# Last output tile: the root-mean-square of the final quarter, with the partial sum of squares carried through a PSUM column into the Square accumulation, across Pool, Vector, Scalar and Tensor engines

A Trainium2 kernel in raw Bass, reviewed for correctness before it was run.

## The reference

~~~python
import jax
import jax.numpy as jnp
from jax import lax
import numpy as np
D_MODEL = 1024
BATCH = 1
SEQ = 512
DEPTH = 1
MIX_WIDTH = D_MODEL
ATT_WIDTH = MIX_WIDTH // 2
ATT_HEAD_DIM = 64
ATT_HEADS = ATT_WIDTH // ATT_HEAD_DIM
ROT_DIM = ATT_HEAD_DIM // 4
ROPE_THETA = 500000.0
MOBA_BLOCK = 256
MOBA_TOPK = 3
Q_CHUNK = 128
MLSTM_WIDTH = MIX_WIDTH - ATT_WIDTH
MLSTM_HEADS = 4
MLSTM_HEAD_DIM = MLSTM_WIDTH // MLSTM_HEADS
MLSTM_CHUNK = 64
CONV_WIDTH = 4
NORM_EPS = 1e-6
IN_SPLITS = (ATT_WIDTH,) * 4 + (MLSTM_WIDTH,) * 5 + (MLSTM_HEADS,) * 2
kernel_name = 'hybrid_moba_mlstm_block'
def rms_norm(x, g):
    xf = x.astype(jnp.float32)
    xf = xf * lax.rsqrt(jnp.mean(xf * xf, axis=-1, keepdims=True) + NORM_EPS)
    return xf.astype(x.dtype) * g
def split_columns(proj):
    idx = []
    acc = 0
    for s in IN_SPLITS[:-1]:
        acc += s
        idx.append(acc)
    return jnp.split(proj, idx, axis=-1)
def partial_rope(x, pos):
    half = ROT_DIM // 2
    inv_freq = jnp.power(ROPE_THETA, -jnp.arange(half, dtype=jnp.float32) * 2.0 / ROT_DIM)
    ang = pos.astype(jnp.float32)[:, None] * inv_freq[None, :]
    cos = jnp.cos(ang)[None, :, None, :].astype(x.dtype)
    sin = jnp.sin(ang)[None, :, None, :].astype(x.dtype)
    x1 = x[..., :half]
    x2 = x[..., half:ROT_DIM]
    return jnp.concatenate([x1 * cos - x2 * sin, x2 * cos + x1 * sin, x[..., ROT_DIM:]], axis=-1)
def causal_depthwise_conv(u, w, b):
    K = w.shape[0]
    S = u.shape[1]
    up = jnp.pad(u, ((0, 0), (K - 1, 0), (0, 0)))
    out = b
    for j in range(K):
        out = out + w[j] * up[:, j:j + S]
    return out
def moba_attention(q, k, v):
    B, S, H, dh = q.shape
    s_pad = -(-S // MOBA_BLOCK) * MOBA_BLOCK
    padw = ((0, 0), (0, s_pad - S), (0, 0), (0, 0))
    q = jnp.pad(q, padw) * (dh ** -0.5)
    k = jnp.pad(k, padw)
    v = jnp.pad(v, padw)
    nb = s_pad // MOBA_BLOCK
    nqc = s_pad // Q_CHUNK
    topk = min(MOBA_TOPK, nb)
    qc_per_block = MOBA_BLOCK // Q_CHUNK
    kb = k.reshape(B, nb, MOBA_BLOCK, H, dh).transpose(0, 3, 1, 2, 4)
    vb = v.reshape(B, nb, MOBA_BLOCK, H, dh).transpose(0, 3, 1, 2, 4)
    kmean = jnp.mean(kb.astype(jnp.float32), axis=3).astype(q.dtype)
    q_chunks = q.reshape(B, nqc, Q_CHUNK, H, dh).transpose(0, 1, 3, 2, 4).reshape(B * nqc, H, Q_CHUNK, dh)
    b_idx = jnp.repeat(jnp.arange(B, dtype=jnp.int32), nqc)
    c_idx = jnp.tile(jnp.arange(nqc, dtype=jnp.int32), B)
    h_ix = jnp.arange(H)[:, None, None]
    blk_ids = jnp.arange(nb)
    def one_chunk(args):
        q_c, b, c = args
        cur = c // qc_per_block
        k_b = kb[b]
        v_b = vb[b]
        gate = jnp.einsum('hqd,hnd->hqn', q_c, kmean[b]).astype(jnp.float32)
        gate = jnp.where(blk_ids < cur, gate, -jnp.inf)
        _, idx = lax.top_k(gate, topk)
        valid = idx < cur
        k_sel = k_b[h_ix, idx]
        v_sel = v_b[h_ix, idx]
        s_sel = jnp.einsum('hqd,hqjld->hqjl', q_c, k_sel).astype(jnp.float32)
        s_sel = jnp.where(valid[..., None], s_sel, -jnp.inf).reshape(H, Q_CHUNK, topk * MOBA_BLOCK)
        k_own = lax.dynamic_index_in_dim(k_b, cur, axis=1, keepdims=False)
        v_own = lax.dynamic_index_in_dim(v_b, cur, axis=1, keepdims=False)
        s_own = jnp.einsum('hqd,hld->hql', q_c, k_own).astype(jnp.float32)
        q_pos = c * Q_CHUNK + jnp.arange(Q_CHUNK)
        k_pos = cur * MOBA_BLOCK + jnp.arange(MOBA_BLOCK)
        s_own = jnp.where(k_pos[None, :] <= q_pos[:, None], s_own, -jnp.inf)
        p = jax.nn.softmax(jnp.concatenate([s_sel, s_own], axis=-1), axis=-1).astype(q_c.dtype)
        p_sel = p[..., :topk * MOBA_BLOCK].reshape(H, Q_CHUNK, topk, MOBA_BLOCK)
        p_own = p[..., topk * MOBA_BLOCK:]
        return (jnp.einsum('hqjl,hqjld->hqd', p_sel, v_sel)
                + jnp.einsum('hql,hld->hqd', p_own, v_own))
    out = lax.map(one_chunk, (q_chunks, b_idx, c_idx))
    out = out.reshape(B, nqc, H, Q_CHUNK, dh).transpose(0, 1, 3, 2, 4).reshape(B, s_pad, H * dh)
    return out[:, :S]
def mlstm_chunkwise(q, k, v, ig, fg):
    B, H, S, d = q.shape
    L = MLSTM_CHUNK
    nc = S // L
    q, k, v = (t.astype(jnp.float32) for t in (q, k, v))
    ig = ig.astype(jnp.float32)
    lf = jax.nn.log_sigmoid(fg.astype(jnp.float32))
    to_chunks = lambda t: jnp.moveaxis(t.reshape(B, H, nc, L, *t.shape[3:]), 2, 0)
    xs = (to_chunks(q), to_chunks(k), to_chunks(v), to_chunks(ig), to_chunks(lf))
    causal = jnp.tril(jnp.ones((L, L), dtype=bool))
    def step(carry, inp):
        C, n, m = carry
        qc, kc, vc, ic, fc = inp
        bcum = jnp.cumsum(fc, axis=-1)
        D = jnp.where(causal, bcum[..., :, None] - bcum[..., None, :] + ic[..., None, :], -jnp.inf)
        inter = bcum + m[..., None]
        m_t = jnp.maximum(inter, jnp.max(D, axis=-1))
        w_inter = jnp.exp(inter - m_t)
        s = jnp.einsum('bhtd,bhsd->bhts', qc, kc) * jnp.exp(D - m_t[..., None])
        num = (w_inter[..., None] * jnp.einsum('bhvd,bhtd->bhtv', C, qc)
               + jnp.einsum('bhts,bhsv->bhtv', s, vc))
        nq = w_inter * jnp.einsum('bhd,bhtd->bht', n, qc) + jnp.sum(s, axis=-1)
        h = num / jnp.maximum(jnp.abs(nq), jnp.exp(-m_t))[..., None]
        b_last = bcum[..., -1]
        g = b_last[..., None] - bcum + ic
        m_new = jnp.maximum(b_last + m, jnp.max(g, axis=-1))
        decay = jnp.exp(b_last + m - m_new)
        w = jnp.exp(g - m_new[..., None])
        C = decay[..., None, None] * C + jnp.einsum('bhs,bhsv,bhsd->bhvd', w, vc, kc)
        n = decay[..., None] * n + jnp.einsum('bhs,bhsd->bhd', w, kc)
        return (C, n, m_new), h
    init = (jnp.zeros((B, H, d, d), jnp.float32), jnp.zeros((B, H, d), jnp.float32),
            jnp.zeros((B, H), jnp.float32))
    _, hs = lax.scan(step, init, xs)
    return jnp.moveaxis(hs, 0, 2).reshape(B, H, S, d)
def setup_inputs(seed: int = 0) -> dict:
    key = jax.random.key(seed)
    ks = jax.random.split(key, 12)
    f32 = jnp.float32
    nrm = lambda k, shape: jax.random.normal(k, shape, f32)
    in_cols = sum(IN_SPLITS)
    return {
        'x': nrm(ks[0], (BATCH, SEQ, D_MODEL)),
        'pre_norm_g': 1.0 + 0.05 * nrm(ks[1], (DEPTH, D_MODEL)),
        'w_in': nrm(ks[2], (DEPTH, D_MODEL, in_cols)) * D_MODEL ** -0.5,
        'mlstm_i_bias': 0.1 * nrm(ks[3], (DEPTH, MLSTM_HEADS)),
        'mlstm_f_bias': jnp.linspace(3.0, 6.0, MLSTM_HEADS, dtype=f32)[None, :] + 0.01 * nrm(ks[4], (DEPTH, MLSTM_HEADS)),
        'conv_w': nrm(ks[5], (DEPTH, CONV_WIDTH, 2 * MLSTM_WIDTH)) * CONV_WIDTH ** -0.5,
        'conv_b': 0.01 * nrm(ks[6], (DEPTH, 2 * MLSTM_WIDTH)),
        'attn_out_g': 1.0 + 0.05 * nrm(ks[7], (DEPTH, ATT_WIDTH)),
        'mlstm_out_g': 1.0 + 0.05 * nrm(ks[8], (DEPTH, MLSTM_WIDTH)),
        'w_out': nrm(ks[9], (DEPTH, MIX_WIDTH, D_MODEL)) * MIX_WIDTH ** -0.5,
        'post_norm_g': 1.0 + 0.05 * nrm(ks[10], (DEPTH, D_MODEL)),
    }
def reference(x, pre_norm_g, w_in, mlstm_i_bias, mlstm_f_bias, conv_w, conv_b,
              attn_out_g, mlstm_out_g, w_out, post_norm_g):
    B, S, _ = x.shape
    pos = jnp.arange(S, dtype=jnp.int32)
    att_heads = lambda t: t.reshape(B, S, ATT_HEADS, ATT_HEAD_DIM)
    ml_heads = lambda t: t.reshape(B, S, MLSTM_HEADS, MLSTM_HEAD_DIM).transpose(0, 2, 1, 3)
    for l in range(DEPTH):
        h = rms_norm(x, pre_norm_g[l])
        proj = jnp.einsum('bsd,dc->bsc', h, w_in[l])
        aq, ak, av, az, mq, mk, mv, mo, mz, mi, mf = split_columns(proj)
        ya = moba_attention(partial_rope(att_heads(aq), pos), partial_rope(att_heads(ak), pos), att_heads(av))
        ya = rms_norm(ya, attn_out_g[l]) * jax.nn.silu(az)
        qk = jax.nn.silu(causal_depthwise_conv(jnp.concatenate([mq, mk], axis=-1), conv_w[l], conv_b[l]))
        mq_c, mk_c = jnp.split(qk, 2, axis=-1)
        hm = mlstm_chunkwise(ml_heads(mq_c), ml_heads(mk_c) * MLSTM_HEAD_DIM ** -0.5, ml_heads(mv),
                             (mi + mlstm_i_bias[l]).transpose(0, 2, 1),
                             (mf + mlstm_f_bias[l]).transpose(0, 2, 1))
        mu = jnp.mean(hm, axis=-1, keepdims=True)
        var = jnp.mean(jnp.square(hm - mu), axis=-1, keepdims=True)
        hm = (hm - mu) * lax.rsqrt(var + NORM_EPS)
        hm = hm.transpose(0, 2, 1, 3).reshape(B, S, MLSTM_WIDTH).astype(x.dtype) * mlstm_out_g[l]
        ym = jax.nn.sigmoid(mo) * hm * jax.nn.silu(mz)
        y = jnp.einsum('bsc,cd->bsd', jnp.concatenate([ya, ym], axis=-1), w_out[l])
        x = x + rms_norm(y, post_norm_g[l])
    return x
_drawn_inputs = setup_inputs
def setup_inputs(seed=0):
    import zlib
    import numpy as np
    out = dict(_drawn_inputs(seed))
    spreads = {}
    factors = {'mlstm_i_bias': 200.0, 'conv_b': 8.0, 'mlstm_out_g': 12.237, 'attn_out_g': 3.435}
    for name, (base, spread) in spreads.items():
        noise = np.random.default_rng([zlib.crc32(name.encode()), seed]).standard_normal(out[name].shape)
        drawn = base * np.exp(spread * noise) if base else spread * noise
        out[name] = jnp.asarray(drawn.astype(out[name].dtype))
    for name, factor in factors.items():
        out[name] = (out[name] * factor).astype(out[name].dtype)
    return out
~~~

## The kernel before

This version passed the check below.

Parts that the change does not touch are left out, as marked.

~~~python
from contextlib import ExitStack
import numpy as np
import concourse.bass as bass
from concourse import mybir
F32 = mybir.dt.float32
F32R = mybir.dt.float32r
ALU = mybir.AluOpType
ACT = mybir.ActivationFunctionType
P = 128
SEQ = 512
D = 1024
NT = SEQ // P
NK = D // P
AW = 512
AH, DH = 8, 64
MH, MD = 4, 128
MV = MD + 2
ROT = DH // 4
HALF = ROT // 2
KCONV = 4
EPS = 1e-6
FAR = -1e30
BIG = 3e38
Q_SCALE = DH ** -0.5
K_SCALE = MD ** -0.5
AQ, AK, AV, AZ, MQ, MK, MVC, MO, MZ, MG = (AW * i for i in range(10))
MIX_W = P - 8
MZ_W = AW - MIX_W
MIX = MG - MIX_W
SLOTS = [("in", "cols", k, MVC) for k in range(NK - 1)]
# ... lines 31 to 39 left out
S_MV, S_MIX, S_AZ, S_AK, S_AQ, S_AV, S_MZ, S_MO, S_OUT = 0, 7, 14, 26, 38, 50, 58, 66, 74
S_Q = (10, 22, 34, 46)
S_QK = S_Q[0]
NSLOT = len(SLOTS)
RAW = 4
RING = 8
AHEAD = 6
X_CHUNKS = ((0, 1), (1, 1), (2, 1), (3, 1), (4, 2), (6, 2))
X_OF = [c for c, (_k, _n) in enumerate(X_CHUNKS) for _ in range(_n)]
X_BEFORE = {0: 0, 1: 1, 2: 2, 3: 3, 4: 4, 5: 5}
WIDE_UNTIL = 4
HALF_SEQ = SEQ // 2
def x_parts(k):
    return k + 2
FIRST_ON_POOL = S_MO
# ... lines 55 to 60 left out
R_PRE, R_AG, R_MG, R_CB, R_CW, R_BIAS, R_END = 0, 8, 12, 16, 24, 56, 58
F_X = 0
F_E, F_PM, F_ACC, F_COS, F_SIN, F_U, F_END = 0, 1280, 2304, 3328, 3840, 4352, 5384
F_SM, F_P, F_YA, F_Y, F_REST = 0, 1024, 2048, 3072, 5120
R_MV, R_QK, R_P, R_KT, R_V, R_SIZE = 0, 4160, 6208, 8768, 12864, 16960
R_PT, R_OUT, R_QT = 0, 2048, 4608
P_AT = [0, 512, 896, 1152]
P_END = 1280
NU = NT * AH
UNITS = [("mv", t) for t in range(NT)]
# ... lines 71 to 73 left out
UNIT_SLOT = {("mv", 3): S_MIX + 3, ("az", 3): S_AZ + 8, ("ak", 3): S_AK + 8, ("av", 3): S_AV + 8, ("aq", 3): S_AQ + 8,
             ("mz", 3): S_MZ + 8, ("mo", 3): S_MO + 8}
UNIT_SLOT.update({("qk", n): S_Q[n // 2] + 2 * (n % 2) + 2 for n in range(2 * MH)})
ST_AT = [S_Q[h] + (10, 8, 8, 8)[h] for h in range(MH)]
PE_ST = {ST_AT[h] + j: (h, j) for h in range(MH) for j in range(NT)}
PE_PV = {ST_AT[h] + NT + t: (h, t) for h in range(MH) for t in range(NT)}
OUT_AT, BACK_AT = (S_AQ + 6, S_AV + 6), (S_AQ + 8, S_AV + 8)
LAST_SLOT = S_MO - 2
LAG_T, LAG_PV, LAG_FOLD, LAG_YT = 2, 3, 5, 6
N_WIDE = AH * (NT - 1)
FOURS_FROM = AH * (NT - 2)
EVENTS = {}
PRIORITY = ("mz", "mz_late", "z", "slot", "z_part", "part", "part_q", "ya_half", "ya", "ya_sq", "ya_ms",
# ... lines 87 to 95 left out
PARTS = {2: 3, 3: 3, 4: 3, 5: 3}
PART_AT = [s for s in range(2, 16) for _ in range(PARTS.get(s, 2))]
OUT_CUTS = {0: 5, 1: 6, 2: 7, 3: 8, 12: 17, 13: 17, 14: 19, 15: 20}
# ... lines 99 to 107 left out
TURNS = sorted([((9, 11, 15, 23)[_n], "ym", _n) for _n in range(NT)] + [
    (19, "ya", 0), (25, "ya", 1), (33, "ya", 2), (37, "ya", 3)])
TURN_BANK = 6
TURN_OF = {_turn[1:]: _n for _n, _turn in enumerate(TURNS)}
# ... lines 112 to 117 left out
OUT_ORDER = ((0, 0, _apart(16), 22), (0, 1, _apart(18), 24), (1, 0, _apart(24), 30), (1, 1, _apart(26), 32),
             (2, 0, [32, 32, 33, 33, 34, 34, 35, 35], 36), (2, 1, [35] * 4 + [36] * 4, 37),
             (3, 0, [37] * 4 + [38] * 4, 39), (3, 1, [37] * 4 + [39] * 4, 40))
OUT_OF = {_out[:2]: _n for _n, _out in enumerate(OUT_ORDER)}
# ... lines 122 to 145 left out
STEPS = max(EVENTS) + 1
# ... lines 147 to 160 left out
SHARED = _sharers()
# ... lines 162 to 182 left out
def build(nc, x, pre_g, w_in, i_bias, f_bias, conv_w, conv_b, attn_g, mlstm_g, w_out, post_g, rope, out):
    with ExitStack() as ctx:
        def sb(name, shape, dt=F32):
            return ctx.enter_context(nc.sbuf_tensor(name, shape, dt))
        def sem(name):
            return ctx.enter_context(nc.semaphore(name))
        xT_hi = sb("xT_hi", [P, NK, SEQ], F32R)
        xT_lo = sb("xT_lo", [P, NK, SEQ], F32R)
        w_raw = sb("w_raw", [P, RAW, AW])
        w_hi = sb("w_hi", [P, RING, AW], F32R)
        w_lo = sb("w_lo", [P, RING, AW], F32R)
        farena = sb("farena", [P, F_END])
        rarena = sb("rarena", [P, R_SIZE], F32R)
        silu_az = sb("silu_az", [P, NT, AW])
        gy = sb("gy", [P, 2, NT, AW])
        stage = sb("stage", [P, NT, AW])
        rbc = sb("rbc", [P, SEQ])
        gains = sb("gains", [P, AW])
        ones = nc.const_aps.tensor(1.0, [P, 1], mybir.dt.bfloat16)
        ident = sb("ident", [P, P])
# ... lines 203 to 207 left out
        pcol = sb("pcol", [P, R_END])
        wide = sb("wide", [P, 2 * AW], F32R)
        aT = sb("aT", [P, NT, 16])
        emt = sb("emt", [P, NT, MH])
# ... lines 212 to 214 left out
        rx_half = sb("rx_half", [P, NT])
        rx_fourth = sb("rx_fourth", [P, NT])
        mhalf = sb("mhalf", [P, NT])
        bns = sb("bns", [P, 2, 6])
        mva = sb("mva", [P, 2, 2])
        den = sb("den", [P, 2])
        num = sb("num", [P, 2, MV])
        y2 = num[:, :, 0:P]
        iden = sb("iden", [P, 2])
        vs1 = sb("vs1", [P, 2])
        vs2 = sb("vs2", [P, 2])
        vr = sb("vr", [P, 2])
        hsc = sb("hsc", [P, 2])
        mx = sb("mx", [P, NU])
        rsum = sb("rsum", [P, NU])
        rrec = sb("rrec", [P, NU])
        ssa = sb("ssa", [P, NT])
        msa = sb("msa", [P, NT])
        ra = sb("ra", [P, NT])
        ssy = sb("ssy", [P, 2 * NT])
        ssq = sb("ssq", [P, 2])
        msy = sb("msy", [P, NT])
        ry = sb("ry", [P, NT])
        bank = [ctx.enter_context(nc.psum_tensor(f"bank{i}", [P, 512], F32)) for i in range(8)]
        def f_part(at, *shape):
            n = int(np.prod(shape))
            v = farena[:, at:at + n]
            return v if len(shape) == 1 else v.rearrange("p (a b) -> p a b", a=shape[0]) if len(shape) == 2 \
                else v.rearrange("p (a b c) -> p a b c", a=shape[0], b=shape[1])
        def r_part(at, *shape):
            n = int(np.prod(shape))
            v = rarena[:, at:at + n]
            return v if len(shape) == 1 else v.rearrange("p (a b) -> p a b", a=shape[0]) if len(shape) == 2 \
                else v.rearrange("p (a b c) -> p a b c", a=shape[0], b=shape[1])
        x_sb = f_part(F_X, NT, D)
        decay_all = f_part(F_E, P_END)
        decay = [decay_all[:, P_AT[j]:P_AT[j] + SEQ - P * j] for j in range(NT)]
        upad = f_part(F_U, 2, 516)
        cacc = f_part(F_ACC, 2, SEQ)
        pm = f_part(F_PM, 2, SEQ)
        qk_hi = r_part(R_QK, 2, SEQ)
        qk_lo = r_part(R_QK + 2 * SEQ, 2, SEQ)
        mv = r_part(R_MV, NT * MH, 2 * MV)
# ... lines 258 to 277 left out
        def shifted(s):
# ... lines 279 to 284 left out
            return f_part(F_REST + (h - 4) * P, P) if h < 6 else (causalT, prow2)[h - 6][:]
        ya = f_part(F_YA, 2, AW)
        yb = f_part(F_Y, 2, D)
        quarter = [slice(AW, AW + AW // 2), slice(AW + AW // 2, D)]
        kT_hi = r_part(R_KT, 4, SEQ)
        kT_lo = r_part(R_KT + 4 * SEQ, 4, SEQ)
# ... lines 291 to 297 left out
        def out_home(n):
# ... lines 299 to 301 left out
            if n == 2:
                return blocks(wide[:, 0:AW]), blocks(wide[:, AW:])
            if n in (3, 13):
                at = (3 - n // 13) * P
# ... lines 306 to 313 left out
        kq_dram = nc.dram_tensor("kq_rows", (2, AH, DH, SEQ), F32, kind="Internal").ap()
        rope_dram = nc.dram_tensor("rope_rows", (ROT, 2 * SEQ), F32, kind="Internal").ap()
        g_dram = nc.dram_tensor("g_rows", (MH, P_END), F32, kind="Internal").ap()
# ... lines 317 to 410 left out
        masked = sem("masked")
        prob_done = sem("prob_done")
        pt_ps = sem("pt_ps")
        pt_hi = sem("pt_hi")
        pt_lo = sem("pt_lo")
        pv_ps = sem("pv_ps")
        y2_done = sem("y2_done")
        yt_ps = sem("yt_ps")
        ya_summed = sem("ya_summed")
        ya_done = sem("ya_done")
        ssa_done = sem("ssa_done")
        msa_done = sem("msa_done")
        ra_done = sem("ra_done")
        ya_gated = sem("ya_gated")
        oa_ps = sem("oa_ps")
        y_done = sem("y_done")
        ssy_done = sem("ssy_done")
        oaq_ps = sem("oaq_ps")
        yq_done = sem("yq_done")
        ssq_done = sem("ssq_done")
        msy_done = sem("msy_done")
        ry_done = sem("ry_done")
        xr_in = [sem(f"xr_in{t}") for t in range(NT)]
        out_ready = sem("out_ready")
        out_done = [sem(f"out_done{t}") for t in range(NT)]
        vchain = sem("vchain")
        block = ctx.enter_context(nc.Block())
        def projected(eng, *p):
            if p in UNIT_SLOT:
                eng.wait_ge(w_used, UNIT_SLOT[p])
            else:
                eng.wait_ge(proj_ps, sum(1 for q in UNITS[:UNITS.index(p) + 1] if q not in UNIT_SLOT))
        def low_done(eng, n):
            eng.wait_ge(w_lo_done[n % 2], n // 2 + 1)
        def shared(kind, n):
            return bank[SHARED[kind, n][0]]
        def turn_tile(n):
            _, kind, i = TURNS[n]
            return 0 if kind == "ym" else 4, NT - 1 - i
        def store(sp, i):
            t = NT - 1 - i
            for c in range(2):
                cols = slice(c * AW, (c + 1) * AW)
                sp.wait_ge(out_ready, 2 * i + c + 1)
                sp.dma_start(out[0, t * P:(t + 1) * P, cols], xr[i][:, cols]).then_inc(out_done[i], 16)
        @block.sync
        def _(sp):
# ... lines 458 to 476 left out
            for n, (mat, kind, k, c) in enumerate(SLOTS):
# ... lines 478 to 492 left out
                if n == S_QK + 6:
                    sp.wait_ge(ssx_done, NT)
                    sp.dma_start(gains[:], attn_g.to_broadcast([P, AW])).then_inc(gain_in, 16)
                for w in range(2):
                    for c in range(2):
# ... lines 498 to 503 left out
                if n == S_AQ + 4:
                    sp.wait_ge(az_gained, NT)
                    sp.dma_start(gains[:], mlstm_g.to_broadcast([P, AW])).then_inc(gain_in, 16)
            sp.wait_ge(v_lo_done, NT)
            sp.dma_start(post, post_g.to_broadcast([P, D])).then_inc(post_in, 16)
# ... lines 509 to 520 left out
            sp.wait_ge(out_ready, 2 * NT - 1)
            sp.dma_start(out[0, 0:P, 0:AW], xr[NT - 1][:, 0:AW]).then_inc(out_done[NT - 1], 16)
            sp.wait_ge(out_ready, 2 * NT + 1)
            sp.dma_start(out[0, 0:P, quarter[1]], xr[NT - 1][:, quarter[1]]).then_inc(out_done[NT - 1], 16)
# ... lines 525 to 527 left out
        def _(g):
            def rows_of(p):
                return p.rearrange("o (c p) -> (o c) p", p=P)
            g.memset(ident[:], 0.0).then_inc(cleared, 1)
            g.memset(prow2[:], 0.0).then_inc(par2_clear, 1)
            g.wait_ge(cleared, 1)
            g.affine_select(out=ident[:], in_=ident[:], compare_op=ALU.not_equal, fill=1.0, base=0,
                            pattern=[[-1, P]], channel_multiplier=1).then_inc(ident_done, 1)
            g.wait_ge(w_hi_done, 3)
            g.wait_ge(par2_clear, 1)
            g.dma_start(prow2[0:4, :], rows_of(attn_g)).then_inc(par2_in, 16)
            g.dma_start(prow2[4:8, :], rows_of(mlstm_g)).then_inc(par2_in, 16)
            g.dma_start(prow2[8:16, :], rows_of(conv_b)).then_inc(par2_in, 16)
            g.dma_start(prow2[16:48, :], conv_w.rearrange("o j (c p) -> (o j c) p", p=P)).then_inc(par2_in, 16)
            for q, bias in enumerate((i_bias, f_bias)):
                row = R_BIAS - R_AG + q
                g.dma_start(prow2[row:row + 1, :].rearrange("o (j h) -> o j h", h=MH),
                            bias.unsqueeze(1).to_broadcast([1, P // MH, MH])).then_inc(par2_in, 16)
            g.dma_start(rope_sb[:], rope.rearrange("(t p) c -> p t c", p=P)).then_inc(rope_in, 16)
            g.memset(causalT[:], 0.0).then_inc(cleared, 1)
            g.memset(rows[7], 1.0).then_inc(cleared, 1)
            g.memset(upad[:, :, 0:KCONV - 1], 0.0).then_inc(cleared, 1)
            g.wait_ge(cleared, 4)
            g.memset(mhalf[:], -0.5).then_inc(consts, 1)
            g.wait_ge(ident_done, 1)
            g.affine_select(out=causalT[:], in_=causalT[:], compare_op=ALU.is_ge, fill=FAR, base=0,
                            pattern=[[1, P]], channel_multiplier=-1).then_inc(consts, 1)
            g.affine_select(out=rows[7].rearrange("p (t c) -> p t c", t=NT),
                            in_=rows[7].rearrange("p (t c) -> p t c", t=NT), compare_op=ALU.is_ge, fill=0.0,
                            base=3, pattern=[[4, NT], [0, P]], channel_multiplier=-1).then_inc(consts, 1)
            g.memset(stage[:, 0, :], 0.0).then_inc(gate_clear, 1)
            g.memset(mv[:, :, MD:MV].bitcast(F32), 1.0).then_inc(mv_ones, 1)
            g.memset(mv[:, :, MV + MD:].bitcast(F32), 0.0).then_inc(mv_ones, 1)
            def rsqrt(dst, src):
                return g.tensor_tensor(dst, src, mhalf[:, 0:src.shape[1]], ALU.pow)
            g.wait_ge(consts, 1)
            g.wait_ge(msx_done, 1)
            rsqrt(rx[:], msx[:]).then_inc(rx_done, 1)
            g.wait_ge(gmax_done, 1)
            g.tensor_tensor(rows[4], rows[1], rows[2], ALU.subtract).then_inc(grows_done, 1)
            g.wait_ge(grows_done, 1)
            for j in range(NT):
                g.dma_start(g_dram[:, P_AT[j]:P_AT[j] + SEQ - P * j], rows[4][MH * j:MH * (j + 1), j * P:])\
                    .then_inc(g_out, 16)
            g.wait_ge(g_out, 16 * NT)
            def decay_rows(h):
# ... lines 574 to 576 left out
            def decay_mask(h):
                g.wait_ge(g_back, 16 * (h + 1))
                for j in range(NT):
                    v = decay[j][:, 0:P]
                    g.tensor_tensor(v, v, causalT[:], ALU.add).then_inc(g_masked, 1)
            def head_rsqrt(n):
                g.wait_ge(var_done, n + 1)
                rsqrt(vr[:], vs2[:]).then_inc(vr_done, 1)
            def cut(n):
                if not on_pool(n):
# ... lines 587 to 606 left out
            for t in range(NT):
                g.wait_ge(az_done, t + 1)
                g.wait_ge(gain_in, 16)
                g.tensor_tensor(silu_az[:, t, :], silu_az[:, t, :], gains[:], ALU.mult).then_inc(az_gained, 1)
            for h in range(1, MH):
                decay_rows(h)
# ... lines 613 to 624 left out
            def ym_gain(t):
                g.wait_ge(ym_done, 2 * MH)
                g.wait_ge(gain_in, 32)
                g.tensor_tensor(ym[:, t, :], ym[:, t, :], gains[:], ALU.mult).then_inc(ym_gained, 1)
            def ym_gate(n, gained):
                t = NT - 1 - n
                g.wait_ge(mz_gated, t + 1)
                g.wait_ge(ym_gained, gained)
                g.tensor_tensor(gate[:, t, :], gate[:, t, :], ym[:, t, :], ALU.mult).then_inc(gate_done, 1)
            def ya_norm(i):
                yv = ya[:, i % 2, :].rearrange("p (h d) -> p h d", h=AH)
                g.wait_ge(rrec_done, i + 1)
                g.wait_ge(ya_summed, 2 * i + 2)
                g.tensor_tensor(yv, yv, rrec[:, AH * i:AH * i + AH].unsqueeze(2).to_broadcast([P, AH, DH]),
                                ALU.mult).then_inc(ya_done, 1)
            for s in range(STEPS):
                for kind, what in EVENTS.get(s, ()):
                    i = what[0]
                    if kind == "cut":
                        cut(i)
                    elif kind == "ya" and i < NT - 2:
                        ya_norm(i)
                    elif kind == "ya_ms":
                        g.wait_ge(msa_done, i + 1)
                        rsqrt(ra[:, i:i + 1], msa[:, i:i + 1]).then_inc(ra_done, 1)
                    elif kind == "y_fin":
                        g.wait_ge(msy_done, i + 1)
                        rsqrt(ry[:, i:i + 1], msy[:, i:i + 1]).then_inc(ry_done, 1)
                if s == 2:
                    head_rsqrt(2 * MH - 1)
                if s == 3:
                    ym_gain(NT - 1)
                    ym_gate(0, 1)
                elif s == 4:
                    ym_gain(2)
                    ym_gain(0)
                elif s == 5:
                    ym_gain(1)
                if 5 <= s < 4 + NT:
                    ym_gate(s - 4, NT)
        def az_evac(a, t):
            projected(a, "az", t)
            a.wait_ge(ssx_done, NT)
            a.activation(silu_az[:, t, :], bank[t][:], ACT.Silu, scale=rx[:, t:t + 1]).then_inc(az_done, 1)
        def mz_evac(a, t):
            projected(a, "mz", t)
            a.wait_ge(rx_half_done, 1)
            a.wait_ge(qt_lo, t + 1)
            a.activation(gate[:, t, :], bank[t][:], ACT.Tanh, scale=rx_half[:, t:t + 1]).then_inc(mz_done, 1)
        def z_evac(a, n):
            t = NT - 1 - n
# ... lines 676 to 678 left out
            if n >= 2:
                a.wait_ge(ym_gated, n - 1)
            a.activation(tmp[:, n % 2, :], shared("z", n)[:], ACT.Tanh, scale=rx_half[:, t:t + 1]).then_inc(z_done, 1)
        @block.scalar
        def _(a):
# ... lines 684 to 693 left out
            def x_hi_half(q):
                half = slice(q * HALF_SEQ, (q + 1) * HALF_SEQ)
                a.wait_ge(xt_ps, q + 1)
                a.wait_ge(par_done, 1)
                a.activation(xT_hi[:, 0, half], bank[4][:, half], ACT.Copy, scale=pcol[:, R_PRE:R_PRE + 1])\
                    .then_inc(xt_hi, 1)
            def x_hi(k):
                a.wait_ge(xt_ps, x_parts(k))
                a.wait_ge(par_done, 1)
                a.activation(xT_hi[:, k, :], bank[4 + k % 2][:], ACT.Copy, scale=pcol[:, R_PRE + k:R_PRE + k + 1])\
                    .then_inc(xt_hi, 1)
            def x_squares(t):
# ... lines 706 to 709 left out
                a.wait_ge(x_rest_in, 16)
                a.activation(silu_az[:, 0:2, :].rearrange("p a c -> p (a c)"), x_sb[:, t, :], ACT.Square, accum_out=ssx[:, t:t + 1]).then_inc(ssx_done, 1)
            def mv_high(t):
                projected(a, "mv", t)
                a.wait_ge(rx_done, 1)
                a.activation(mv[:, t * MH:(t + 1) * MH, 0:MD], bank[t][:].rearrange("p (h d) -> p h d", h=MH), ACT.Copy,
                             scale=rx[:, t:t + 1]).then_inc(mv_hi_done, 1)
            a.dma_start(prow[:], pre_g.rearrange("o (c p) -> (o c) p", p=P)).then_inc(par_in, 16)
            a.activation(ssx[:, 0:1], ones, ACT.Copy)
# ... lines 719 to 736 left out
            a.wait_ge(absf_done, 1)
            a.activation(rows[1], rows[0], ACT.Exp, scale=-1.0).then_inc(expf_done, 1)
            for t in range(NT):
                mv_high(t)
# ... lines 741 to 746 left out
            def rope_scale():
                a.wait_ge(rope_in, 16)
                a.wait_ge(rx_done, 1)
                for t in range(NT):
                    a.activation(rope_mixed[:, t * 2 * ROT:(t + 1) * 2 * ROT].rearrange("p (j q) -> p q j", q=2),
                                 rope_sb[:, t, :].rearrange("p (q j) -> p q j", q=2), ACT.Copy,
                                 scale=rx[:, t:t + 1]).then_inc(rope_scaled, 1)
            def rope_evac():
                a.wait_ge(rope_ps, 1)
# ... lines 756 to 773 left out
            def v_copy(t):
                projected(a, "av", t)
                a.wait_ge(kq_out[1], 16 * NT)
                a.activation(stage[:, t, :], bank[t][:], ACT.Copy, scale=rx[:, t:t + 1]).then_inc(v_raw, 1)
            def v_high(t):
                a.wait_ge(v_raw, t + 1)
# ... lines 780 to 791 left out
            for b in range(S_QK, LAST_SLOT + 1):
# ... lines 793 to 806 left out
                if b == S_QK + 3:
                    a.wait_ge(gmax_done, 1)
                    a.wait_ge(gate_clear, 1)
                    a.activation(gate_rows[32:48, :], rows[2], ACT.Copy, scale=-1.0).then_inc(gneg_done, 1)
                if b == ST_AT[0]:
                    a.wait_ge(aT_done, 1)
# ... lines 813 to 851 left out
            def junk_free():
                a.wait_ge(ym_gained, NT)
                for kind, done in (("ya", ssa_done), ("y", ssy_done)):
                    if squares[kind]:
                        a.wait_ge(done, squares[kind])
            def exp_of(s):
                n = (unit(s)[0] + 1) * P
                a.wait_ge(masked, masked_at(s))
                if s >= 2:
                    a.wait_ge(pt_ps, s - 1)
                a.activation(prob[:, s % 2, 0:n], shifted(s), ACT.Exp, scale=-1.0, bias=mx[:, s:s + 1],
                             accum_out=rsum[:, s:s + 1]).then_inc(prob_done, 1)
            def pt_high(u):
                n = (unit(u)[0] + 1) * P
# ... lines 866 to 869 left out
            for s in range(STEPS):
# ... lines 871 to 888 left out
                for kind, what in events:
                    i = what[0]
                    if kind == "ya_sq":
                        a.wait_ge(ya_done, i + 1)
                        junk_free()
                        squares["ya"] += 1
                        a.activation(gains[:], ya[:, i % 2, :], ACT.Square,
                                     accum_out=ssa[:, i:i + 1]).then_inc(ssa_done, 1)
                    elif kind == "y_sq":
                        i, c = what
                        n = OUT_OF[i, c]
                        a.wait_ge(oa_ps, n + 1)
                        junk_free()
                        squares["y"] += 1
                        a.activation(gains[:], shared("y", n)[:], ACT.Square,
                                     accum_out=ssy[:, 2 * i + c:2 * i + c + 1]).then_inc(ssy_done, 1)
                    elif kind == "y_q_sq":
                        q = what[0]
                        a.wait_ge(oaq_ps, q + 1)
                        junk_free()
                        if q:
                            a.wait_ge(ssq_done, q)
                        a.activation(gains[:, 0:AW // 2], bank[(5, 7)[q]][:, 0:AW // 2], ACT.Square,
                                     accum_out=ssq[:, q:q + 1]).then_inc(ssq_done, 1)
                    elif kind == "cut" and i >= S_OUT:
                        out_cut(i)
            a.wait_ge(out_ready, 2 * NT)
            a.dma_start(out[0, 0:P, quarter[0]], xr[NT - 1][:, quarter[0]]).then_inc(out_done[NT - 1], 16)
        @block.vector
        def _(v):
            links = [0]
            def link(ins):
                links[0] += 1
                ins.then_inc(vchain, 1)
                v.wait_ge(vchain, links[0])
            def f32(ap):
                return ap.bitcast(F32)
            def cut(n):
                if on_pool(n):
                    return
                v.wait_ge(w_hi_done, n + 1)
                cols = slice(0, width(n))
                lo, raw, hi = w_lo[:, n % RING, cols], w_raw[:, n % RAW, cols], f32(w_hi[:, n % RING, cols])
                if by_blocks(n):
                    lo, raw, hi = by_block_order(lo), by_head_order(raw), by_block_order(hi)
# ... lines 934 to 966 left out
            v.wait_ge(ssx_done, NT)
            v.tensor_scalar(msx[:], ssx[:], 1.0 / D, EPS, ALU.mult, ALU.add).then_inc(msx_done, 1)
            v.wait_ge(rx_done, 1)
            v.tensor_scalar(rx_half[:], rx[:], 0.5, None, ALU.mult).then_inc(rx_half_done, 1)
            v.tensor_scalar(rx_fourth[:], rx[:], 0.25, None, ALU.mult).then_inc(rx_half_done, 1)
            cut(RING + 1)
            v.wait_ge(rbc_ps, 1)
# ... lines 974 to 987 left out
            def gate_low():
                v.wait_ge(gate_sb, 1)
                link(v.tensor_scalar(rows[3], f_rows[96:112, :], bcol[:, 1:2], 0.0, ALU.add, ALU.min))
                v.wait_ge(expf_done, 1)
                v.tensor_scalar(rows[2], rows[1], 1.0, None, ALU.add).then_inc(onep_done, 1)
                v.wait_ge(onep_done, 1)
                link(v.scalar_tensor_tensor(out=rows[1], in0=rows[2], scalar=-1.0, in1=rows[1], op0=ALU.add,
                                            op1=ALU.subtract))
                link(v.tensor_tensor(rows[3], rows[3], rows[1], ALU.add))
            def gate_sums():
                v.wait_ge(ln_done, 1)
                link(v.tensor_tensor(rows[3], rows[3], rows[0], ALU.subtract))
                link(v.tensor_tensor(rows[0], rows[3], rows[7], ALU.mult))
                link(v.tensor_tensor_scan(rows[1], rows[7], rows[0], 0.0, ALU.mult, ALU.add))
            def gate_maxima():
                v.wait_ge(igate_done, 1)
                v.tensor_tensor_scan(rows[2], rows[3], rows[6], 0.0, ALU.add, ALU.max).then_inc(gmax_done, 1)
                v.wait_ge(gate_clear, 1)
                v.tensor_tensor(gate_rows[0:16, :], rows[6], rows[1], ALU.subtract).then_inc(gdiff_done, 1)
# ... lines 1007 to 1013 left out
            def conv(n):
# ... lines 1015 to 1020 left out
                tap = [pcol[:, R_CW + 8 * j + c:R_CW + 8 * j + c + 1] for j in range(KCONV)]
                link(v.tensor_scalar(acc, u[:, 0:SEQ], tap[0], pcol[:, R_CB + c:R_CB + c + 1], ALU.mult, ALU.add))
                for j in range(1, KCONV):
                    ins = v.scalar_tensor_tensor(out=acc, in0=u[:, j:j + SEQ], scalar=tap[j], in1=acc, op0=ALU.mult,
# ... lines 1025 to 1048 left out
            def head_sum(h, t):
# ... lines 1050 to 1053 left out
                v.tensor_reduce(num[:, t % 2, :], bank[7 - t % 2][:, 0:2 * MV].rearrange("p (a c) -> p c a", a=2),
                                mybir.AxisListType.X, ALU.add).then_inc(num_done, 1)
            def head_stats(n):
                h, t0 = n // 2, 2 * (n % 2)
# ... lines 1058 to 1071 left out
                link(v.tensor_tensor(vs1[:], vs1[:], iden[:], ALU.mult))
                v.tensor_scalar(vs2[:], vs1[:], EPS, None, ALU.add).then_inc(var_done, 1)
                v.wait_ge(rx_half_done, 2)
                link(v.tensor_tensor(iden[:], iden[:], rx_fourth[:, t0:t0 + 2], ALU.mult))
# ... lines 1076 to 1084 left out
            def kq_rows(w, m):
# ... lines 1086 to 1097 left out
                link(v.tensor_tensor(turned, turned, rope_t[1], ALU.mult))
                v.tensor_tensor(by_dims[:, 0, :], by_dims[:, 0, :], turned, ALU.add).then_inc(kq_ready, 1)
                v.wait_ge(kq_ready, NT * w + 1)
            def k_low(m):
# ... lines 1102 to 1159 left out
            def turn(n):
                k, t = turn_tile(n)
                part = (slice(None), slice(k, k + 4), slice(t * P, (t + 1) * P))
                v.wait_ge(turn_hi, n + 1)
                v.tensor_tensor(xT_lo[part], bank[TURN_BANK][:].rearrange("p (k c) -> p k c", k=4), f32(xT_hi[part]),
                                ALU.subtract).then_inc(turn_lo, 1)
            def mz_gate(t):
                v.wait_ge(mz_done, t + 1)
                v.scalar_tensor_tensor(out=gate[:, t, :], in0=gate[:, t, :], scalar=1.0, in1=bank[t][:], op0=ALU.add,
                                       op1=ALU.mult).then_inc(mz_gated, 1)
            def z_gate(n):
                t = NT - 1 - n
                v.wait_ge(z_done, n + 1)
                v.wait_ge(gate_done, n + 1)
                v.scalar_tensor_tensor(out=ym[:, t, :], in0=tmp[:, n % 2, :], scalar=1.0, in1=gate[:, t, :], op0=ALU.add,
                                       op1=ALU.mult).then_inc(ym_gated, 1)
            def ya_half(i, q):
# ... lines 1177 to 1183 left out
                v.tensor_reduce(ya[:, i % 2, :].rearrange("p (h d) -> p h d", h=AH)[:, 4 * q:4 * q + 4, :],
                                bank[3 if i < NT - 1 else 2 + q][:].rearrange("p (h a d) -> p h d a", h=4, a=2), mybir.AxisListType.X,
                                ALU.add).then_inc(ya_summed, 1)
            def y2_sum(u):
                v.wait_ge(pv_ps, u + 2)
# ... lines 1189 to 1192 left out
                v.tensor_reduce(y2, bank[2][:].rearrange("p (u a q) -> p u q a", u=2, a=2), mybir.AxisListType.X,
                                ALU.add).then_inc(y2_done, 2)
            def mask(s):
                n = (unit(s)[0] + 1) * P
# ... lines 1197 to 1202 left out
                v.tensor_tensor_reduce(shifted(s), bank[score_bank(s)][:, at:at + n], causal[:, SEQ - n:], -Q_SCALE,
                                       BIG, ALU.add, ALU.min, mx[:, s:s + 1]).then_inc(masked, 1)
            def pt_low(u):
                n = (unit(u)[0] + 1) * P
# ... lines 1207 to 1221 left out
                v.tensor_tensor(yv, yv, rrec[:, AH * i:AH * i + AH].unsqueeze(2).to_broadcast([P, AH, DH]),
                                ALU.mult).then_inc(ya_done, 1)
            def ya_scale(i):
                v.wait_ge(ssa_done, i + 1)
                v.tensor_scalar(msa[:, i:i + 1], ssa[:, i:i + 1], 1.0 / AW, EPS, ALU.mult, ALU.add).then_inc(msa_done, 1)
            def ya_gate(i):
                t = NT - 1 - i
                v.wait_ge(ya_done, i + 1)
                v.wait_ge(ra_done, i + 1)
                v.wait_ge(az_gained, NT)
                v.scalar_tensor_tensor(out=silu_az[:, t, :], in0=ya[:, i % 2, :], scalar=ra[:, i:i + 1],
                                       in1=silu_az[:, t, :], op0=ALU.mult, op1=ALU.mult).then_inc(ya_gated, 1)
            def y_gain(i, c):
                n, cols = OUT_OF[i, c], slice(c * AW, (c + 1) * AW)
                v.wait_ge(ssy_done, n + 1)
                v.wait_ge(post_in, 16)
                if i >= 2:
                    v.wait_ge(out_ready, 2 * (i - 1))
                v.tensor_tensor(yb[:, i % 2, cols], shared("y", n)[:], post[:, cols], ALU.mult).then_inc(y_done, 1)
            def y_quarter(q):
                i, cols = NT - 1, quarter[q]
                if q == 1:
                    y_mean(i)
                v.wait_ge(ssq_done, q + 1)
                v.wait_ge(post_in, 16)
                v.wait_ge(out_ready, 2 * (i - 1))
                v.tensor_tensor(yb[:, i % 2, cols], bank[(5, 7)[q]][:, 0:AW // 2], post[:, cols],
                                ALU.mult).then_inc(yq_done, 1)
                if q == 0:
                    v.wait_ge(ssy_done, 2 * NT - 1)
                    link(v.tensor_scalar(msy[:, i:i + 1], ssy[:, 2 * i:2 * i + 1], ssq[:, 0:1], 1.0 / D, ALU.add,
                                         ALU.mult))
                    link(v.tensor_scalar(msy[:, i:i + 1], msy[:, i:i + 1], EPS, None, ALU.add))
            def y_mean(i):
                if i == NT - 1:
                    v.wait_ge(ssq_done, 2)
                    v.scalar_tensor_tensor(out=msy[:, i:i + 1], in0=ssq[:, 1:2], scalar=1.0 / D, in1=msy[:, i:i + 1],
                                           op0=ALU.mult, op1=ALU.add).then_inc(msy_done, 1)
                    return
                v.wait_ge(ssy_done, OUT_OF[i, 1] + 1)
                link(v.tensor_scalar(msy[:, i:i + 1], ssy[:, 2 * i:2 * i + 1], ssy[:, 2 * i + 1:2 * i + 2], 1.0 / D,
                                     ALU.add, ALU.mult))
                v.tensor_scalar(msy[:, i:i + 1], msy[:, i:i + 1], EPS, None, ALU.add).then_inc(msy_done, 1)
            def y_out(i, c):
                cols = slice(c * AW, (c + 1) * AW)
                v.wait_ge(ry_done, i + 1)
                v.wait_ge(xr_in[i], 16)
                v.wait_ge(y_done, min(OUT_OF[i, c] + 1, 2 * NT - 1))
                if (i, c) == (NT - 1, 1):
                    v.wait_ge(yq_done, 2)
                for cols in quarter if (i, c) == (NT - 1, 1) else (cols,):
                    v.scalar_tensor_tensor(out=xr[i][:, cols], in0=yb[:, i % 2, cols], scalar=ry[:, i:i + 1],
                                           in1=xr[i][:, cols], op0=ALU.mult, op1=ALU.add).then_inc(out_ready, 1)
            for s in range(STEPS):
                events = EVENTS.get(s, ())
                if s < 2 or 4 <= s < N_WIDE:
                    mask(s)
                if AH <= s < FOURS_FROM:
                    mask(s + 2 * AH)
                if s == 1:
# ... lines 1282 to 1304 left out
                for kind, what in events:
# ... lines 1306 to 1317 left out
                    elif kind == "y_fin" and what[0] < NT - 1:
                        y_mean(*what)
                    elif kind == "y_end":
                        y_out(*what)
        @block.tensor
        def _(pe):
# ... lines 1324 to 1327 left out
            def x_part(k, t):
                cols = slice(t * P, (t + 1) * P)
                return xT_hi[:, k, cols], xT_lo[:, k, cols]
            def w_part(n, cols=slice(0, AW)):
                return w_hi[:, n % RING, cols], w_lo[:, n % RING, cols]
            def keep_busy(n, cols=AW):
                for _ in range(n):
                    pe.matmul(bank[7][:, 0:cols], ones.to_broadcast([P, P]), ones.to_broadcast([P, cols]), start=True,
# ... lines 1336 to 1662 left out
_INS = ["x", "pre_norm_g", "w_in", "mlstm_i_bias", "mlstm_f_bias", "conv_w", "conv_b", "attn_out_g", "mlstm_out_g",
# ... lines 1664 to 1669 left out
def kernel(**inputs):
# ... lines 1671 to 1675 left out
    args = [nc.dram_tensor(n, a.shape, mybir.dt.from_np(a.dtype), kind="ExternalInput").ap() for n, a in arrays.items()]
    args.append(nc.dram_tensor("out_y", (1, SEQ, D), F32, kind="ExternalOutput").ap())
# ... lines 1678 to 1681 left out
~~~

## The change

The tail of the kernel waits on the mean square of the last output tile, and a Vector add stands between the last Square and Pool's power of minus one half. The change takes that add off the path. Everything known before the last quarter (the first half, the first quarter and `D * EPS`) is summed early; Pool takes its square root, and Vector places it as a 257th column beside the last quarter in `bank[7]`. One scaled Square with accumulation then yields the complete mean square with epsilon, and Pool raises `ssq[:, 1:2]` directly.

~~~diff
--- before.py
+++ after.py
@@ -232,8 +232,10 @@
         msa = sb("msa", [P, NT])
         ra = sb("ra", [P, NT])
         ssy = sb("ssy", [P, 2 * NT])
         ssq = sb("ssq", [P, 2])
+        phalf = sb("phalf", [P, 1])
+        root = sb("root", [P, 1])
         msy = sb("msy", [P, NT])
         ry = sb("ry", [P, NT])
         bank = [ctx.enter_context(nc.psum_tensor(f"bank{i}", [P, 512], F32)) for i in range(8)]
         def f_part(at, *shape):
@@ -428,8 +430,11 @@
         oaq_ps = sem("oaq_ps")
         yq_done = sem("yq_done")
         ssq_done = sem("ssq_done")
         msy_done = sem("msy_done")
+        phalf_done = sem("phalf_done")
+        root_done = sem("root_done")
+        root_put = sem("root_put")
         ry_done = sem("ry_done")
         xr_in = [sem(f"xr_in{t}") for t in range(NT)]
         out_ready = sem("out_ready")
         out_done = [sem(f"out_done{t}") for t in range(NT)]
@@ -548,8 +553,9 @@
             g.memset(rows[7], 1.0).then_inc(cleared, 1)
             g.memset(upad[:, :, 0:KCONV - 1], 0.0).then_inc(cleared, 1)
             g.wait_ge(cleared, 4)
             g.memset(mhalf[:], -0.5).then_inc(consts, 1)
+            g.memset(phalf[:], 0.5).then_inc(phalf_done, 1)
             g.wait_ge(ident_done, 1)
             g.affine_select(out=causalT[:], in_=causalT[:], compare_op=ALU.is_ge, fill=FAR, base=0,
                             pattern=[[1, P]], channel_multiplier=-1).then_inc(consts, 1)
             g.affine_select(out=rows[7].rearrange("p (t c) -> p t c", t=NT),
@@ -648,9 +654,15 @@
                         g.wait_ge(msa_done, i + 1)
                         rsqrt(ra[:, i:i + 1], msa[:, i:i + 1]).then_inc(ra_done, 1)
                     elif kind == "y_fin":
                         g.wait_ge(msy_done, i + 1)
-                        rsqrt(ry[:, i:i + 1], msy[:, i:i + 1]).then_inc(ry_done, 1)
+                        if i == NT - 1:
+                            g.wait_ge(phalf_done, 1)
+                            g.tensor_tensor(root[:], msy[:, i:i + 1], phalf[:], ALU.pow).then_inc(root_done, 1)
+                            g.wait_ge(ssq_done, 2)
+                            rsqrt(ry[:, i:i + 1], ssq[:, 1:2]).then_inc(ry_done, 1)
+                        else:
+                            rsqrt(ry[:, i:i + 1], msy[:, i:i + 1]).then_inc(ry_done, 1)
                 if s == 2:
                     head_rsqrt(2 * MH - 1)
                 if s == 3:
                     ym_gain(NT - 1)
@@ -907,10 +919,11 @@
                         a.wait_ge(oaq_ps, q + 1)
                         junk_free()
                         if q:
                             a.wait_ge(ssq_done, q)
-                        a.activation(gains[:, 0:AW // 2], bank[(5, 7)[q]][:, 0:AW // 2], ACT.Square,
-                                     accum_out=ssq[:, q:q + 1]).then_inc(ssq_done, 1)
+                            a.wait_ge(root_put, 1)
+                        a.activation(gains[:, 0:AW // 2 + q], bank[(5, 7)[q]][:, 0:AW // 2 + q], ACT.Square,
+                                     scale=D ** -0.5 if q else 1.0, accum_out=ssq[:, q:q + 1]).then_inc(ssq_done, 1)
                     elif kind == "cut" and i >= S_OUT:
                         out_cut(i)
             a.wait_ge(out_ready, 2 * NT)
             a.dma_start(out[0, 0:P, quarter[0]], xr[NT - 1][:, quarter[0]]).then_inc(out_done[NT - 1], 16)
@@ -1239,26 +1252,22 @@
                     v.wait_ge(out_ready, 2 * (i - 1))
                 v.tensor_tensor(yb[:, i % 2, cols], shared("y", n)[:], post[:, cols], ALU.mult).then_inc(y_done, 1)
             def y_quarter(q):
                 i, cols = NT - 1, quarter[q]
-                if q == 1:
-                    y_mean(i)
+                if q == 0:
+                    v.wait_ge(ssy_done, 2 * NT - 1)
+                    link(v.tensor_scalar(msy[:, i:i + 1], ssy[:, 2 * i:2 * i + 1], D * EPS, None, ALU.add))
+                else:
+                    v.wait_ge(root_done, 1)
+                    v.tensor_copy(bank[7][:, AW // 2:AW // 2 + 1], root[:]).then_inc(root_put, 1)
                 v.wait_ge(ssq_done, q + 1)
+                if q == 0:
+                    v.tensor_tensor(msy[:, i:i + 1], msy[:, i:i + 1], ssq[:, 0:1], ALU.add).then_inc(msy_done, 1)
                 v.wait_ge(post_in, 16)
                 v.wait_ge(out_ready, 2 * (i - 1))
                 v.tensor_tensor(yb[:, i % 2, cols], bank[(5, 7)[q]][:, 0:AW // 2], post[:, cols],
                                 ALU.mult).then_inc(yq_done, 1)
-                if q == 0:
-                    v.wait_ge(ssy_done, 2 * NT - 1)
-                    link(v.tensor_scalar(msy[:, i:i + 1], ssy[:, 2 * i:2 * i + 1], ssq[:, 0:1], 1.0 / D, ALU.add,
-                                         ALU.mult))
-                    link(v.tensor_scalar(msy[:, i:i + 1], msy[:, i:i + 1], EPS, None, ALU.add))
             def y_mean(i):
-                if i == NT - 1:
-                    v.wait_ge(ssq_done, 2)
-                    v.scalar_tensor_tensor(out=msy[:, i:i + 1], in0=ssq[:, 1:2], scalar=1.0 / D, in1=msy[:, i:i + 1],
-                                           op0=ALU.mult, op1=ALU.add).then_inc(msy_done, 1)
-                    return
                 v.wait_ge(ssy_done, OUT_OF[i, 1] + 1)
                 link(v.tensor_scalar(msy[:, i:i + 1], ssy[:, 2 * i:2 * i + 1], ssy[:, 2 * i + 1:2 * i + 2], 1.0 / D,
                                      ALU.add, ALU.mult))
                 v.tensor_scalar(msy[:, i:i + 1], msy[:, i:i + 1], EPS, None, ALU.add).then_inc(msy_done, 1)
~~~

## The check

The check is the build for the chip, then a run in the instruction-level simulator with its race detector on. The run must end, and the outputs must be finite and agree with the reference within bounds. The ways it can end:

A. it passes
B. a data race: two accesses to the same memory (SBUF, PSUM or DRAM) that nothing orders, a PSUM bank conflict among them
C. a semaphore race: a wait that different increments can meet, or an increment or clear that is not ordered with a wait and can change what the wait sees
D. deadlock or hang: instructions wait on each other for ever, whether the build finds the cycle, the simulator stops, or the run times out
E. NaN or inf turns up in an output or on the way
F. wrong values: finite, but they differ from the reference by more than the check allows
G. a read of memory that was never written or still holds another tile's data, or an access out of bounds
H. the build refuses the kernel: no space, an operand or instruction that the hardware rules do not allow, or a check of the builder such as low-precision accumulation
I. the chip stops the program with an error

## The review, before the run

**Numerics.** `msy = ssy + D*EPS + ssq0` and `root = msy ** 0.5`. The last Square uses `scale=D ** -0.5` over 257 columns, so `ssq[:, 1]` is (sum of y² over the quarter + msy) / D. That is the old mean plus EPS. The scale is exactly 1/32, and q = 0 keeps scale 1.0. This is sound.

**`msy`, `root`, `ssq`, `ry`.**
- The `link` orders the two Vector updates of `msy`.
- Pool waits for `msy_done` i+1 = 4. Three increments come from `y_mean(0..2)`, and the fourth now comes from `y_quarter(0)`.
- The fourth must follow `y_mean(2)` in Vector's order. `OUT_ORDER` finishes tile 2 at steps 36 and 37, and the last quarters come after step 39, so this looks right although the event table is not shown.
- `root` has one writer and one reader, ordered by `root_done`.
- Pool reads `ssq[:, 1:2]` after `ssq_done` 2.

**Deadlock.**
- The chain is Scalar q=0, Vector sum, Pool root, Vector copy, Scalar q=1, Pool `ry`.
- Vector's copy comes before its own `ssq_done` 2 wait, and Pool's root comes before Pool's. There is no cycle.
- `phalf_done`, `root_done` and `root_put` each get one increment and one wait at 1.

**Junk and shapes.** `gains[:, 0:257]` fits in 512 columns. The second Square waits for `ssq_done` 1 before overwriting. `phalf` is filled by Pool and waited for. The PSUM write is fp32, as required. The two new tensors are `[P, 1]`. SBUF is fairly full but should hold them.

**`bank[7]`, the place that deserves least trust.**
- Tensor accumulates the second quarter in `bank[7][:, 0:256]`. Scalar may read it only after `oaq_ps` reaches 2.
- The new Vector write is `v.tensor_copy(bank[7][:, AW // 2:AW // 2 + 1], root[:])`. Its only new guard is `v.wait_ge(root_done, 1)`.
- Tracing that back: `root_done` follows `msy_done` 4, which follows `ssq_done` 1, which follows `oaq_ps` 1. This proves that the first quarter, in bank 5, is complete.
- The second quarter's last matmul makes the second increment of `oaq_ps`, so it comes later on Tensor's queue. No visible wait places it before or after the copy.
- The removed `y_mean(NT - 1)` began with `ssq_done` 2. Vector therefore used to touch bank 7 only after Tensor and Scalar had finished there. The new write comes ahead of that wait.

The overlap is also likely in time. The second quarter needs up to 24 matmuls of 256 columns if each of eight k tiles takes three split products. At about 107 ns each that is 1.3 µs for half of them and 2.6 µs for all. One Square, a small add, Pool's power and the bank 5 multiply take roughly 1 µs. The shortcut gains time only if the copy lands before Tensor ends, so the design invites the overlap.

Disjoint columns do not make this safe. The Trainium skill's "PSUM — Partial Sum Buffer" page says that two engines in the same bank and partition quadrant collide even at different addresses. Tensor writing against Vector writing is among the measured collisions, and the colliding Vector write is mostly dropped. The copy spans all 128 partitions, so all four quadrants are exposed.

The rest of the code respects banks: the two quarters have separate banks 5 and 7, and `y_gain` waits for Scalar's `ssy_done` before reading the same bank. The copy lacks a wait such as `v.wait_ge(oaq_ps, 2)`. A `start=True` matmul clears written-bits and not data, so column 256 itself should not be lost to accumulation.

The later accesses are ordered. Scalar waits for both `oaq_ps` 2 and `root_put` 1, and Vector's multiply waits for `ssq_done` 2. The remaining doubt is whether the detector compares whole banks or only overlapping bytes. By bytes, column 256 does not meet columns 0 to 255, and the run would pass.

Chances: A 0.20, B 0.69, C 0.02, D 0.02, E 0.01, F 0.02, G 0.01, H 0.02, I 0.01.

Forecast: B

## The result

The version failed with a data race.

~~~text
PsumBankConflict: PSUM bank conflict (core 0): DVE WRITE(bank7) and the earlier PE WRITE(bank7) both use PSUM bank 7, partitions 0-31, and nothing orders them: the earlier instruction is PE instruction #1610 and engine DVE is only synchronized with PE instructions through #1598. Two engines may not access one 2048-byte PSUM bank within the same 32-partition quadrant at the same time, reads included and whether or not their bytes overlap (here partitions 0-127 on PE and 0-127 on DVE): the bank is one single-ported RAM per partition and the hardware does not arbitrate. On trn2 the NEFF runs to completion and NRT reports TRAINIUM_NC_ERROR_TYPE_PSUM_COLLISION (NRT_EXEC_COMPLETED_WITH_ERR, code 1004), a colliding read can return corrupted data and a colliding Activation or DVE write is mostly dropped; measured for every pairing of a PE write, an Activation read or write and a DVE read or write in one block, clean across quadrants and across banks. Order the two with a semaphore wait, or put them on different banks. (neuron-cc's scheduler fences such pairs, in a pass concourse does not run; Tile serializes the accesses to each PSUM bank.)
Prior Instruction I-4707 :  PE Matmult out=[dt.float32@bank7_set:[[512, 128], [1, 256]]] in=[dt.float32r@rarena_set+10176:[[16960, 128], [512, 2], [1, 128]], dt.float32r@xT_lo_set+3584:[[4096, 128], [1, 128]]] start_tensor_calc=False stop_tensor_calc=True tile_size=(128, 128) tile_position=(0, 0)  update:S[oaq_ps]++1
Current Instruction I-2444 : DVE TensorCopy wait:S[root_done]>=1 out=[dt.float32@bank7_set+256:[[512, 128], [1, 1]]] in=[dt.float32@root_set:[[1, 128], [1, 1]]]  update:S[root_put]++1
~~~

## The repair

A later version passed the same check. Against the failing version:

~~~diff
--- before.py
+++ after.py
@@ -1252,18 +1252,19 @@
                     v.wait_ge(out_ready, 2 * (i - 1))
                 v.tensor_tensor(yb[:, i % 2, cols], shared("y", n)[:], post[:, cols], ALU.mult).then_inc(y_done, 1)
             def y_quarter(q):
                 i, cols = NT - 1, quarter[q]
                 if q == 0:
                     v.wait_ge(ssy_done, 2 * NT - 1)
                     link(v.tensor_scalar(msy[:, i:i + 1], ssy[:, 2 * i:2 * i + 1], D * EPS, None, ALU.add))
                 else:
                     v.wait_ge(root_done, 1)
+                    v.wait_ge(oaq_ps, 2)
                     v.tensor_copy(bank[7][:, AW // 2:AW // 2 + 1], root[:]).then_inc(root_put, 1)
                 v.wait_ge(ssq_done, q + 1)
                 if q == 0:
                     v.tensor_tensor(msy[:, i:i + 1], msy[:, i:i + 1], ssq[:, 0:1], ALU.add).then_inc(msy_done, 1)
                 v.wait_ge(post_in, 16)
                 v.wait_ge(out_ready, 2 * (i - 1))
                 v.tensor_tensor(yb[:, i % 2, cols], bank[(5, 7)[q]][:, 0:AW // 2], post[:, cols],
                                 ALU.mult).then_inc(yq_done, 1)
             def y_mean(i):
~~~

## Why

The fault is in the `else` branch of `y_quarter`. These lines run on Vector for the second quarter:

`v.wait_ge(root_done, 1)`
`v.tensor_copy(bank[7][:, AW // 2:AW // 2 + 1], root[:]).then_inc(root_put, 1)`

The wait shows that the value to be copied exists. It says nothing about the bank that receives it.

Traced backwards, `root_done` comes from Pool's power. Pool first waits for the fourth `msy_done`, which Vector raises in `y_quarter(0)` after `ssq_done` 1. Scalar raises `ssq_done` 1 after waiting for `oaq_ps` 1. The chain therefore ends at Tensor's first `oaq_ps` increment, which marks the quarter in bank 5 as finished.

The quarter in bank 7 is marked by the second increment. The tool prints the matmul that makes it: PE instruction #1610, with output `bank7_set:[[512, 128], [1, 256]]`, `stop_tensor_calc=True` and `S[oaq_ps]++1`. Its stationary operand is `xT_lo_set+3584`. Since 3584 = 7 × 512, this is k tile 7 at column 0, so the matmul belongs to output tile t = 0.

Vector is known to be synchronized only through #1598, so twelve PE instructions lie beyond what it knows. The last entry of `OUT_ORDER` puts four k tiles at step 39, and three products for each would make twelve. That fits #1598 being the end of the first quarter. The matmul loop is left out, so this remains an inference.

The byte ranges do not overlap. Tensor writes columns 0 to 255 and Vector writes column 256, at `bank7_set+256`. Both accesses span partitions 0 to 127. The checker judges by bank and 32-partition quadrant, and its message names partitions 0-31 first.

Before the change, Vector reached bank 7 in this function only after `y_mean(NT - 1)`, which began for that tile with `v.wait_ge(ssq_done, 2)`. Scalar raises that count after it has waited for `oaq_ps` 2. The change removed that wait from in front of this function's first bank 7 access and put a new access there. The remaining `v.wait_ge(ssq_done, q + 1)` comes after the copy, so it protects only the multiply.

The repair is the single line `v.wait_ge(oaq_ps, 2)` before the copy. The second `oaq_ps` increment is attached to matmul #1610 itself. The Trainium skill's "PSUM — Partial Sum Buffer" page states that an increment attached to an engine instruction fires on its completion, and that matmuls complete in program order. The wait therefore covers #1610 and every earlier write of that quarter. This is a real cure and does not merely silence the check.

The older `root_done` wait must stay, because it orders the read of `root`. `root_put` already ordered Scalar's Square after the copy. The repair leaves the arithmetic, `phalf` and Pool's two powers alone, and they have no part in the fault.

The repaired copy now follows Tensor's last write, so it lies between that write and the last Square. No timing is shown, so whether the shortcut still saves time is unsettled. Also unsettled is how often the copy and the matmuls would have met in time: the checker reports missing order, not measured overlap.

## On a chip

Yes, if the copy and a matmul into bank 7 meet in time: the Trainium skill's "PSUM — Partial Sum Buffer" page and the tool message say the run completes with status 1004 and a colliding Vector write is mostly dropped. Where the write is dropped, column 256 would hold its old contents or Tensor's data; by the code, the last Square would then add that value's square in place of `msy`, and those rows of output tile t = 0 would be scaled wrongly. No chip run is shown.

## The review in hindsight

The forecast was right, in letter and in place. The deciding step traced `root_done` back to `oaq_ps` 1 and observed that this proves only bank 5 complete, while the second increment comes later on Tensor's queue. Comparing with the removed `ssq_done` 2 wait in `y_mean` confirmed it, and the suggested `v.wait_ge(oaq_ps, 2)` is the line of the repair.

The remaining doubt, about a detector that compares bytes, was resolved by the message: it counts the whole bank per quadrant.

One statement went further than its support: "The shortcut gains time only if the copy lands before Tensor ends". The repaired version keeps the scheme with the copy after Tensor's last write, and no timing is shown either way. The durations in the review were not needed, since the missing order alone brings the report.

## What to carry to other kernels

When a change adds a write into a PSUM bank, check three orders separately: that the source value is ready, that every other engine has finished its earlier accesses to the bank, and that the later ones wait for the write. Free columns do not help, because conflicts go by bank and 32-partition quadrant. When a wait is removed or an access is moved ahead of it, list what that wait also protected, and trace the new wait back to the exact increment it proves; here it proved count 1 where count 2 was needed.
